# A change to a kernel

A Trainium2 kernel in raw Bass. Each change is traced through the code before it is run; then its result is given, and at the end why.

## The inputs

From the reference program:

~~~python
D_MODEL = 1024
BATCH = 1
SEQ = 512
DEPTH = 1
DEC_BATCH = 1
DEC_SEQ = 64
PAST_LEN = 256
EPS = 1e-6
F32 = jnp.float32
CHUNK = 64
N_PAST_CHUNKS = 8
BAND = (N_PAST_CHUNKS + 1) * CHUNK
WINDOW = N_PAST_CHUNKS * CHUNK
H_A = 8
DH_A = 64
WIDTH_A = H_A * DH_A
REL_CLIP = 128
H_B = 4
DK_B = 32
DV_B = 64
WIDTH_B = H_B * DV_B
GATE_RANK = 16
GATE_TAU = 16.0
H_C = 4
P_C = 64
WIDTH_C = H_C * P_C
N_GROUPS_C = 2
D_STATE = 64
CONV_W = 4
CONV_CH = WIDTH_C + 2 * N_GROUPS_C * D_STATE
D_MIX = WIDTH_A + WIDTH_B + WIDTH_C
IN_SPLIT = (WIDTH_A, WIDTH_A, WIDTH_A,
            H_B * DK_B, H_B * DK_B, WIDTH_B, GATE_RANK, WIDTH_B,
            WIDTH_C, CONV_CH, H_C)
IN_COLS = sum(IN_SPLIT)
N_EXPERT_GROUPS = 4
EXPERTS_PER_GROUP = 4
N_EXPERTS = N_EXPERT_GROUPS * EXPERTS_PER_GROUP
TOP_K_IN_GROUP = 2
D_EXPERT = 256
kernel_name = 'hybrid_streaming_encoder_step'
~~~

The reference program's inputs, by name, type and shape:

~~~text
x_prompt: float32 [1, 512, 1024]
x_sample: float32 [1, 64, 1024]
cache_k_a: float32 [1, 1, 256, 8, 64]
cache_v_a: float32 [1, 1, 256, 8, 64]
state_gla: float32 [1, 1, 4, 32, 64]
state_conv: float32 [1, 1, 3, 512]
state_ssm: float32 [1, 1, 4, 64, 64]
norm1_w: float32 [1, 1024]
w_in: float32 [1, 1024, 3092]
rel_bias_table: float32 [1, 8, 257]
gla_w_gate_up: float32 [1, 16, 128]
gla_b_gate: float32 [1, 128]
gla_norm_w: float32 [1, 64]
ssm_conv_w: float32 [1, 4, 512]
ssm_conv_b: float32 [1, 512]
ssm_dt_bias: float32 [1, 4]
ssm_a_log: float32 [1, 4]
ssm_d: float32 [1, 4]
ssm_norm_w: float32 [1, 256]
w_out: float32 [1, 1024, 1024]
norm2_w: float32 [1, 1024]
router_group_w: float32 [1, 1024, 4]
router_group_b: float32 [1, 4]
router_expert_w: float32 [1, 1024, 16]
router_expert_b: float32 [1, 16]
exp_w_gate: float32 [1, 16, 1024, 256]
exp_w_up: float32 [1, 16, 1024, 256]
exp_w_down: float32 [1, 16, 256, 1024]
final_norm_w: float32 [1024]
~~~

## The kernel

This version passes the check below. Parts that the changes do not touch are left out, as marked.

~~~python
from contextlib import ExitStack
import concourse.bass as bass
import numpy as np
from concourse import mybir
from concourse.alu_op_type import AluOpType as ALU
ACT = mybir.ActivationFunctionType
AX = mybir.AxisListType
F32 = mybir.dt.float32
I32 = mybir.dt.int32
U32 = mybir.dt.uint32
BF16 = mybir.dt.bfloat16
P = 128
def encoder_layer(nc, ins, outs):
    (x_prompt, x_sample, cache_k, cache_v, state_gla, state_conv, state_ssm, norm1_w, w_in, rel_table,
     gate_up, b_gate, gla_norm_w, conv_w, conv_b, dt_bias, a_log, d_skip, ssm_norm_w, w_out, norm2_w,
     rg_w, rg_b, re_w, re_b, exp_gate, exp_up, exp_down, final_w) = ins
    (y_prompt, y_sample, o_pk, o_pv, o_pg, o_pc, o_ps, o_sk, o_sv, o_sg, o_sc, o_ss) = outs
    D = x_prompt.shape[2]
    SEQ, DEC = x_prompt.shape[1], x_sample.shape[1]
    KD = D // P
    NT = SEQ // P + 1
    TOK = SEQ + DEC
    ROWS = [P] * (NT - 1) + [DEC]
    T0 = [P * i for i in range(NT)]
    HA, DH = cache_k.shape[3], cache_k.shape[4]
    WA = HA * DH
# ... lines 27 to 30 left out
    NE, _, FE = exp_gate.shape[1:]
    NG = rg_w.shape[2]
# ... lines 33 to 37 left out
    CAP = P
# ... lines 39 to 53 left out
    with ExitStack() as ctx:
        sems = {}
        def S(name):
            if name not in sems:
                sems[name] = ctx.enter_context(nc.semaphore(name))
            return sems[name]
        place = [0]
        def sb(name, shape, dt=F32, at=None):
            size = int(np.prod(shape[1:])) * mybir.dt.size(dt)
            size += (-size) % 32
            if at is None:
                at = place[0]
                place[0] += size
            return nc.alloc_sbuf_tensor_at(name, shape, dt, offset=base + at), at, at + size
# ... lines 68 to 70 left out
        wring, _, _ = sb("weight_ring", [P, NSLOT, KD * SLOT_W])
        down, down_at, down_end = sb("down_ring", [P, 2, FE // P * D])
        ident, _, _ = sb("ident", [P, P])
        triu, _, _ = sb("triu", [P, P])
        striu, _, _ = sb("striu", [P, P])
        ones, _, _ = sb("ones", [P, P])
        par, _, _ = sb("params_T", [P, 64])
        small, _, _ = sb("small", [P, 256])
        hT, hT_at, hT_end = sb("hT", [P, KD, TOK])
        mixT, mixT_at, e = sb("mixT", [P, KD, TOK])
        cso, _, e = sb("conv_state_out", [4, 2, CH], at=mixT_at)
        sto, _, e = sb("ssd_state_out", [PC, 2, 2 * P], at=e)
        assert e <= mixT_at + 4 * WA // P * TOK
        iot, _, e = sb("iota", [P, 2, P], I32, at=mixT_at + 4 * WA // P * TOK)
        lvf, _, e = sb("level_compare", [P, 3, P], at=e)
        prow, _, e = sb("params_rows", [64, P], at=e)
        gth, _, e = sb("gates_tanh", [P, 2, 512], at=e)
        assert e <= mixT_at + 4 * KD * TOK
        stage, stage_at, _ = sb("stage", [P, 2, D])
        mixer_at = place[0]
        kB, _, _ = sb("gla_kT", [P, TOK])
        qB, _, _ = sb("gla_qT", [P, TOK])
        bcum, _, _ = sb("gla_b", [P, TOK])
        wup, _, _ = sb("gla_w_up", [RANK, HB * DK])
        qbd, _, _ = sb("gla_q_blocks", [P, HB, P])
        qE, _, _ = sb("gla_q_decayed", [P, 2, HB, P])
        kE, _, _ = sb("gla_k_decayed", [P, 2, P])
        dif, _, _ = sb("gla_exponents", [P, 2, P])
        att, _, _ = sb("gla_scores", [P, HB, P])
        qs, _, _ = sb("gla_q_from_start", [P, P])
        kd, _, _ = sb("gla_k_to_end", [P, P])
        kdn, _, _ = sb("gla_k_to_end_nat", [P, P])
        Sg, _, _ = sb("gla_state", [P, 2, HB, DV])
        bv, _, _ = sb("gla_v", [P, NT, HB * DV])
        ogz, _, _ = sb("gates", [P, NT, HB * DV + HC * PC])
        lmask, _, _ = sb("level_masks", [P, 8, P], mybir.dt.uint8)
        gv, _, _ = sb("gla_o", [P, HB * DV])
        gt, _, _ = sb("gla_o_tmp", [P, HB * DV])
        xpre, _, e = sb("conv_in", [P, CH // P, TOK + 6], at=down_at)
# ... lines 110 to 115 stand in the diff
        xdt, _, _ = sb("ssd_x_dt", [P, HC, PC])
        xw, _, _ = sb("ssd_x_w", [P, HC, PC])
        xD, _, _ = sb("ssd_x_skip", [P, HC, PC])
        hst, _, _ = sb("ssd_state", [P, 2, 2, PC])
        yv, _, _ = sb("ssd_y", [P, HC * PC])
        yt, _, _ = sb("ssd_tmp", [P, HC * PC])
        xc, xc_at, xc_end = sb("conv_out", [P, CH // P, TOK + 4])
        ckT, _, e = sb("att_cached_kT", [P, WA // P, PAST], at=xc_at)
        cv, _, e = sb("att_cached_v", [P, PAST // P, WA], at=e)
        assert e <= xc_end
        qT, qT_at, _ = sb("att_qT", [P, WA // P, TOK])
        kT, kT_at, kT_end = sb("att_kT", [P, WA // P, TOK])
        V, _, _ = sb("att_v", [P, NT, WA])
        mixer_end = place[0]
        rtab, _, _ = sb("bias_table", [HA, 2 * CLIP + 1], at=qT_at)
        xrel, _, e = sb("bias_table_long", [HA, 384], at=qT_at + 1056)
        gtmp, _, e = sb("gla_tmp", [P, 2, TOK], at=kT_at)
        lrT, _, e = sb("gla_lowrank", [RANK, TOK], at=e)
        assert e <= kT_end
        bias, _, e = sb("att_bias", [P, HA, 2 * P], at=hT_at)
        Pm, _, e = sb("att_p", [P, 2, 512], at=e)
# ... lines 137 to 159 stand in the diff
        moe_end = e
        rw, _, _ = sb("router_w", [P, KD, NG + NE])
        rb, _, _ = sb("router_b", [P, NG + NE])
        desc, _, _ = sb("router_order", [P, 4])
        ebase, _, _ = sb("expert_base", [P, NE])
        ri, _, _ = sb("router_index", [P, 64], I32)
        slot_i, _, _ = sb("slot_iota_i", [P, CAP], I32)
        slot_f, _, _ = sb("slot_iota", [P, CAP])
        zmap, _, _ = sb("zero_map", [P, ROUNDS * SPAN // P], I32)
        dtw, _, _ = sb("dt_work", [P, 10, NT * HC])
        assert moe_end <= mixer_end, (moe_end, mixer_end)
        assert base + place[0] <= nc.sbuf_usable_end
        A_SSQ, A_MS, A_RS, A_MH = 0, 8, 16, 24
# ... lines 173 to 180 left out
        bank = [ctx.enter_context(nc.psum_tensor(f"bank{b}", [P, 512], F32)) for b in range(8)]
        relpos_d = nc.dram_tensor("relative_bias", [HA, 384], F32, kind="Internal").ap()
        h2_d = nc.dram_tensor("h2_rows", [TOK, D], F32, kind="Internal").ap()
        map_d = nc.dram_tensor("slot_tokens", [ROUNDS * SPAN, 1], I32, kind="Internal").ap()
        y_d = nc.dram_tensor("slot_outputs", [ROUNDS * SPAN, D], F32, kind="Internal").ap()
# ... lines 186 to 190 left out
        def tile_x(i, lo=0, hi=None):
            hi = D if hi is None else hi
            return x_prompt[0, T0[i]:T0[i] + P, lo:hi] if i < NT - 1 else x_sample[0, :, lo:hi]
        groups = [(C_BQ, 512), (C_LR, RANK + 512), (C_XBC, CH), (C_Q, WA), (C_K, WA), (C_V, WA)]
        G_B, G_LR, G_XBC, G_Q, G_K, G_V, G_WO0, G_WO1, G_EXP = range(9)
        def ring(g, width):
            return wring[:, g % NSLOT, 0:KD * width].rearrange("p (k c) -> p k c", k=KD)
        def w_done(g):
# ... lines 199 to 204 stand in the diff
        def seq(i):
            return i // (NT - 1)
        def nkeys(i):
            return T0[i] + P if i < NT - 1 else PAST + DEC
        def cols(i):
            c = T0[i] + (3 if i == NT - 1 else 0)
            return slice(c, c + ROWS[i])
        lev_key = [("lev", i, n) for i in range(NT) for n in range(len(levels(i)) - 1)]
        n_lev = [sum(len(levels(j)) for j in range(i)) for i in range(NT + 1)]
        def full(eng, key):
            b, n, _ = fills[key]
            eng.wait_ge(S(f"bank{b}_full"), n)
            return bank[b]
        def filled(eng, key):
            full(eng, key)
        def drained(eng, key):
            b, _, n = fills[key]
            eng.wait_ge(S(f"bank{b}_free"), n)
        def free(ins, key):
            ins.then_inc(S(f"bank{fills[key][0]}_free"), 1)
        @block.tensor
        def _(pe):
            mm, tr = nc.tensor.matmul, nc.tensor.transpose
            def fill(key, b):
                if count[b] > 0:
                    pe.wait_ge(S(f"bank{b}_free"), count[b])
                count[b] += 1
                full_count[b] += 1
                fills[key] = (b, full_count[b], count[b])
                return bank[b]
            def done(ins, key):
                ins.then_inc(S(f"bank{fills[key][0]}_full"), 1)
# ... lines 237 to 239 left out
            done(tr(o[:, 0:NPAR], prow[0:NPAR, :], ident[0:NPAR, 0:NPAR]), "par")
# ... lines 241 to 264 left out
            def landed(g):
                pe.wait_ge(S(f"w{g % NSLOT}_in"), w_done(g))
# ... lines 267 to 447 left out
            pe.wait_ge(S("conv_out"), 4)
            pe.wait_ge(S("zeroed"), 1)
# ... lines 450 to 475 left out
            def scores(n):
                i, h = divmod(n, HA)
                r, j, p0 = ROWS[i], h // 2, (h % 2) * DH
                if n == (NT - 1) * HA:
                    pe.wait_ge(S("cached_v_in"), 16)
                q = qT[p0:p0 + DH, j, T0[i]:T0[i] + r]
                o = fill(("S", n), 4 + h % 2)
                if i < NT - 1:
                    last = mm(o[0:r, 0:nkeys(i)], q, kT[p0:p0 + DH, j, 0:nkeys(i)], start=True, stop=True)
                else:
                    mm(o[0:r, 0:PAST], q, ckT[p0:p0 + DH, j, :], start=True, stop=True)
                    last = mm(o[0:r, PAST:PAST + DEC], q, kT[p0:p0 + DH, j, SEQ:TOK], start=True, stop=True)
                done(last, ("S", n))
            def weigh(n):
                i, h = divmod(n, HA)
# ... lines 491 to 495 left out
                for c, w_ in blocks:
                    last = tr(o[0:w_, (c // P) * r:(c // P) * r + r], Pm[0:r, n % 2, c:c + w_], ident[0:r, 0:r])
                done(last, ("PT", n))
            def values(n):
                i, h = divmod(n, HA)
# ... lines 501 to 507 left out
                for c, w_ in blocks:
                    b = c // P
                    if i < NT - 1:
                        v = V[0:w_, b, h * DH:(h + 1) * DH]
                    else:
                        v = cv[0:w_, b, h * DH:(h + 1) * DH] if c < PAST else V[0:w_, NT - 1, h * DH:(h + 1) * DH]
                    last = mm(bank[i % 2][0:r, h * DH:(h + 1) * DH], PT[0:w_, n % 2, b * r:(b + 1) * r], v,
                              start=(b == 0), stop=(b == len(blocks) - 1))
                last.then_inc(S("pv"), 1)
# ... lines 517 to 572 stand in the diff
                r = ROWS[i]
                for j in range(i):
                    mm(o[0:r, i * NE:(i + 1) * NE], ones_b[:, 0:r], picked[:, j, :], start=(j == 0), stop=False)
                last = mm(o[0:r, i * NE:(i + 1) * NE], before_b[0:r, 0:r], picked[0:r, i, :], start=(i == 0), stop=True)
            done(last, "pos")
            o = fill("tot", 2)
            for i in range(NT):
                r = ROWS[i]
                last = mm(o[:, 0:NE], ones_b[0:r, :], picked[0:r, i, :], start=(i == 0), stop=(i == NT - 1))
            done(last, "tot")
            def expert_ids(e):
# ... lines 584 to 587 left out
                for i in range(NT):
                    r = ROWS[i]
                    last = mm(o[:, 0:2], onehot[0:r, e % 2, i, :], tokid[0:r, i, :], start=(i == 0), stop=(i == NT - 1))
                done(last, ("ids", e))
            def expert_in(e):
                pe.wait_ge(S(f"xg{e % 2}_in"), 16 * (e // 2 + 1))
                for hf in range(2):
                    o = fill(("xgT", e, hf), hf)
                    for k in range(4):
                        last = tr(o[:, k * CAP:(k + 1) * CAP], xg[:, e % 2, (4 * hf + k) * P:(4 * hf + k + 1) * P], ident[:, :])
                    done(last, ("xgT", e, hf))
            def expert_up(e):
                g = G_EXP + e
                pe.wait_ge(S(f"w{g % NSLOT}_in"), w_done(g))
                drained(pe, ("xgT", e, 0))
                drained(pe, ("xgT", e, 1))
                w = wring[:, g % NSLOT, 0:2 * KD * FE].rearrange("p (u k f) -> p k u f", u=2, k=KD)
                o = fill(("gu", e), 2 + e % 2)
                for k in range(KD):
                    last = mm(o[:, :], xgT[:, e % 2, k, :], w[:, k], start=(k == 0), stop=(k == KD - 1))
# ... lines 608 to 614 left out
            def expert_down(e):
                drained(pe, ("hT", e))
                pe.wait_ge(S(f"down{e % 2}_in"), 16 * (e // 2 + 1))
# ... lines 618 to 667 left out
        def _(sp):
            def load(dst, src, sem):
                sp.dma_start(dst, src).then_inc(S(sem), 16)
# ... lines 671 to 684 left out
            for i in range(2, NT):
                filled(sp, ("xT", i - 2, 1))
                load(stage[0:ROWS[i], i % 2, :], tile_x(i), f"x{i % 2}_in")
            load(rtab[:, :], rel_table[0], "table_in")
            bc = lambda a, r: a.broadcast_to([P, r])
            load(small[:, A_AL:A_AL + HC], bc(a_log, HC), "ssd_params_in")
            load(small[:, A_DTB:A_DTB + HC], bc(dt_bias, HC), "ssd_params_in")
            load(small[:, A_D:A_D + HC], bc(d_skip, HC), "ssd_params_in")
            load(wup[:, :], gate_up[0], "wup_in")
            for h in range(HC):
                at = (2 * (h % 2) + h // 2) * NS
                load(yt[0:PC, at:at + NS], state_ssm[0, 0, h], "state_in")
            for g in (1, 2):
                c, w = groups[g]
                load(ring(g, w), w_in[0, :, c:c + w].rearrange("(k p) c -> p k c", p=P), f"w{g}_in")
            sp.wait_ge(S("zeroed"), 1)
            for h in range(HB):
                load(Sg[h * DK:(h + 1) * DK, 1, h, :], state_gla[0, 0, h], "gla_state_in")
            load(map_d.rearrange("(p c) one -> p (c one)", p=P), zmap[:, :], "map_zero")
            load(rw[:, :, 0:NG], rg_w[0].rearrange("(k p) c -> p k c", p=P), "router_w_in")
            load(rw[:, :, NG:NG + NE], re_w[0].rearrange("(k p) c -> p k c", p=P), "router_w_in")
            load(rb[:, 0:NG], bc(rg_b, NG), "router_b_in")
            load(rb[:, NG:NG + NE], bc(re_b, NE), "router_b_in")
            filled(sp, ("xT", NT - 1, 1))
            load(stage[:, :, 0:WA], cache_k[0, 0].rearrange("(c p) h d -> p c (h d)", p=P), "cached_k_in")
            last_use = {G_B: ("bv", NT - 1), G_LR: ("ogz", NT - 1), G_XBC: ("xbc", 3, 1), G_Q: ("q", 7), G_K: ("k", 7),
                        G_V: ("v", NT - 1), G_WO0: ("wo", NT - 1, 0), G_WO1: ("wo", NT - 1, 1)}
            for g in (G_Q, G_K, G_V, G_WO0, G_WO1):
                filled(sp, last_use[g - NSLOT])
                src = (w_in[0, :, groups[g][0]:groups[g][0] + WA] if g <= G_V
                       else w_out[0, :, (g - G_WO0) * 512:(g - G_WO0 + 1) * 512])
                load(ring(g, 512), src.rearrange("(k p) c -> p k c", p=P), f"w{g % NSLOT}_in")
            sp.wait_ge(S("bias_in"), 16)
            sp.wait_ge(S("cached_v_in"), 16)
            drained(sp, ("goT", NT - 1))
            drained(sp, ("syT", NT - 1))
            drained(sp, ("stT", 1))
            sp.wait_ge(S("states_out"), 16 * (2 * HB + 4 + 2))
            for i in range(NT):
# ... lines 724 to 741 stand in the diff
            with sp.If(fullest > CAP):
                with sp.Fori(0, MORE) as t:
                    dst = wring[:, 0, 0:2 * KD * FE].rearrange("p (u k f) -> p u k f", u=2, k=KD)
                    e = t % NE
                    for u, w in ((0, exp_gate), (1, exp_up)):
                        sp.dma_start(dst[:, u], w[0, bass.ds(e, 1)].rearrange("o (k p) f -> p (o k) f", p=P)
                                     ).then_inc(S("more_w"), 16)
                    sp.dma_start(down[:, 0, :].rearrange("p (j d) -> p j d", j=FE // P),
                                 exp_down[0, bass.ds(e, 1)].rearrange("o (j p) d -> p (o j) d", p=P)
                                 ).then_inc(S("more_w"), 16)
                    sp.wait_ge(S("more_y"), t + 1)
                    sp.sem_inc(S("more_y_seen"), 1)
            sp.nop()
        @block.gpsimd
        def _(pool):
            chain = [0]
            def link(ins):
                chain[0] += 1
                ins.then_inc(S("pool_chain"), 1)
                pool.wait_ge(S("pool_chain"), chain[0])
            g = nc.gpsimd
            link(g.memset(ones[:, :], 1.0))
            link(g.affine_select(out=triu[:, :], in_=ones[:, :], pattern=[[1, P]], compare_op=ALU.is_ge, fill=0.0,
                                 base=0, channel_multiplier=-1))
            link(g.affine_select(out=striu[:, :], in_=ones[:, :], pattern=[[1, P]], compare_op=ALU.is_gt, fill=0.0,
                                 base=0, channel_multiplier=-1))
            g.tensor_tensor(ident[:, :], triu[:, :], striu[:, :], ALU.subtract).then_inc(S("consts"), 1)
# ... lines 769 to 782 left out
            g.iota(ri[:, 40:44], pattern=[[-1, 4]], base=4, channel_multiplier=0).then_inc(S("zeroed"), 1)
            pool.wait_ge(S("zeroed"), 1)
            def inv_rms(col, out, n, rows, need, count, sem):
# ... lines 786 to 831 left out
            for e in range(NE):
# ... lines 833 to 835 left out
                g.indirect_dma_start(out=xg[:, e % 2, :], out_offset=None, in_=h2_d,
                                     in_offset=bass.IndirectOffsetOnAxis(ap=ri[:, 16 + e:17 + e].bitcast(U32), axis=0)
                                     ).then_inc(S(f"xg{e % 2}_in"), 16)
            def combine(slots):
                for i in range(NT):
# ... lines 841 to 843 left out
                    for k, dst in ((0, xg[0:r, i % 2, :]), (1, xgT[0:r, i % 2, :, :].rearrange("p k c -> p (k c)"))):
                        index = ri[0:r, k * NT + i:k * NT + i + 1].bitcast(U32)
                        g.indirect_dma_start(out=dst, out_offset=None, in_=slots,
                                             in_offset=bass.IndirectOffsetOnAxis(ap=index, axis=0)
                                             ).then_inc(S(f"yg{i % 2}_in"), 16)
# ... lines 849 to 856 left out
            with pool.If(fullest > CAP):
                pool.wait_ge(S("slots"), 1)
                pool.wait_ge(S("map_zero"), 16)
                for k in range(2):
                    for i in range(NT):
                        r = ROWS[i]
                        index = ri[0:r, k * NT + i:k * NT + i + 1].bitcast(U32)
                        g.indirect_dma_start(out=map_d, out_offset=bass.IndirectOffsetOnAxis(ap=index, axis=0),
                                             in_=ri[0:r, 32 + i:33 + i], in_offset=None).then_inc(S("map_written"), 16)
                pool.wait_ge(S("map_written"), 16 * 2 * NT)
                with pool.Fori(0, MORE) as t:
                    g.dma_start(ri[:, 61:62], map_d[bass.ds(t * CAP + SPAN, CAP), :]).then_inc(S("more_ids"), 16)
# ... lines 869 to 880 left out
        def _(act):
            a = nc.scalar.activation
            own = [0]
            def link(ins):
                own[0] += 1
                ins.then_inc(S("act_chain"), 1)
                act.wait_ge(S("act_chain"), own[0])
            def store(dst, src, sem):
                act.dma_start(dst, src).then_inc(S(sem), 16)
            def squares(i, rows, src, dump, sem):
                if i:
                    act.wait_ge(S(sem), i)
                a(dump, src, ACT.Square, accum_out=small[0:rows, A_SSQ + i:A_SSQ + i + 1]).then_inc(S(sem), 1)
            full(act, "par")
            free(a(par[:, 0:NPAR], bank[4][:, 0:NPAR], ACT.Copy), "par")
            for i in range(NT):
                r = ROWS[i]
                act.wait_ge(S(f"x{i % 2}_in"), 16 * (i // 2 + 1))
# ... lines 899 to 906 left out
            act.wait_ge(S("zeroed"), 1)
# ... lines 908 to 934 left out
            a(xpre[:, :, SEQ + 3:SEQ + 6], par[:, GCS:GCS + 12].rearrange("p (t j) -> p j t", j=4),
              ACT.Copy).then_inc(S("conv_state_placed"), 1)
            moved = [0]
            def move(key):
# ... lines 939 to 952 left out
                else:
                    dst = o_pk[0, 0, at] if n < NT - 1 else o_sk[0, 0]
                    src, sem = stage[0:r, n % 2, WA:2 * WA], f"k_out{n % 2}"
# ... lines 956 to 959 left out
                store(dst.rearrange("t h d -> t (h d)"), src, sem)
# ... lines 961 to 968 left out
            def tanh(j):
                act.wait_ge(S("conv_sum"), j + 1)
                if j:
                    act.wait_ge(S("conv_out"), j)
# ... lines 973 to 987 left out
            for i in range(NT):
# ... lines 989 to 1009 left out
                free(a(xnat[0:r, :], bank[2][0:r, 0:3 * P], ACT.Copy), ("xn", i))
# ... lines 1011 to 1018 left out
                free(a(kdn[0:r, :], bank[1][0:r, 0:P], ACT.Copy), ("kdT", i))
                full_mix(("go", i))
                free(a(gv[0:r, :], bank[7][0:r, 0:HB * DV], ACT.Copy), ("go", i))
                for key, b, c, kt in ((("goT", i), 7, (GGN, GGN), WA // P), (("syT", i), 2, (GSN, GSN + 1), WA // P + 2)):
                    full_mix(key)
                    a(mixT[:, kt, t0:t1], bank[b][:, 0:r], ACT.Copy, scale=par[:, c[0]:c[0] + 1])
                    free(a(mixT[:, kt + 1, t0:t1], bank[b][:, r:2 * r], ACT.Copy, scale=par[:, c[1]:c[1] + 1]), key)
                if i >= NT - 2:
                    s = seq(i)
                    drained(act, ("gkv", i))
                    for h in range(HB):
                        store((o_pg, o_sg)[s][0, 0, h], Sg[h * DK:(h + 1) * DK, s, h, :], "states_out")
            for s in range(2):
                full_mix(("stT", s))
                free(a(sto[:, s, :], bank[2][0:PC, 0:2 * P], ACT.Copy), ("stT", s))
                drained(act, ("stT", s))
                o = (o_ps, o_ss)[s][0, 0].rearrange("(g j) p n -> j p g n", j=2)
                for j in range(2):
                    store(o[j], sto[:, s, j * P:(j + 1) * P].rearrange("p (g n) -> p g n", g=2), "states_out")
            filled(act, ("stT", 1))
            act.dma_start(cv[:, :, :], cache_v[0, 0].rearrange("(c p) h d -> p c (h d)", p=P)).then_inc(S("cached_v_in"), 16)
            for c in range(PAST // P):
# ... lines 1041 to 1048 stand in the diff
                    act.wait_ge(S("negmax"), n + 1)
                    if n >= 2:
                        filled(act, ("PT", n - 2))
# ... lines 1052 to 1058 stand in the diff
                    full(act, ("PT", m))
                    if m >= 2:
                        act.wait_ge(S("pv"), m - 1)
                    src, nb, rest = bank[6 + m % 2], nk // P, nk % P
# ... lines 1063 to 1078 stand in the diff
            a(rt[:, R_V, :, 0:1], rt[:, R_V, :, 0:1], ACT.Exp).then_inc(S("router_exp"), 1)
            for e in range(-1, NE + 1):
                if 0 <= e < NE:
                    full(act, ("gu", e))
                    if e >= 2:
                        drained(act, ("gu", e - 2))
                    a(sg[:, e % 2, :], bank[2 + e % 2][:, 0:FE], ACT.Silu).then_inc(S("silu"), 1)
                if e >= 1:
                    d = e - 1
                    full(act, ("hT", d))
                    free(a(hidT[:, d % 2, :, :],
                           bank[4 + d % 2][:, 0:FE // P * CAP].rearrange("p (j c) -> p j c", j=FE // P), ACT.Copy),
                         ("hT", d))
                if e + 1 < NE:
                    full(act, ("xgT", e + 1, 0))
                    free(a(xgT[:, (e + 1) % 2, 0:4, :], bank[0][:, :].rearrange("p (k c) -> p k c", k=4), ACT.Copy),
                         ("xgT", e + 1, 0))
                if e >= 1:
                    if d >= 2:
                        act.wait_ge(S(f"y_out{d % 2}"), 16 * (d // 2))
                    full(act, ("ye", d, 0))
                    free(a(ye[:, d % 2, 0:512], bank[6][:, :], ACT.Copy), ("ye", d, 0))
                    drained(act, ("ye", d, 0))
                    drained(act, ("ye", d, 1))
                    store(y_d[d * CAP:(d + 1) * CAP, :], ye[:, d % 2, :], f"y_out{d % 2}")
            act.wait_ge(S("max_count"), 1)
            fullest = act.value_load(ri[0:1, 60:61], min_val=0, max_val=TOK)
            act.wait_ge(S("y_out0"), 16 * (NE // 2))
            act.wait_ge(S("y_out1"), 16 * (NE // 2))
            with act.If(fullest > CAP):
                with act.Fori(0, MORE) as t:
                    act.wait_ge(S("more_turned"), t + 1)
                    a(xgT[:, 0, 0:4, :], bank[0][:, :].rearrange("p (k c) -> p k c", k=4), ACT.Copy)
                    a(xgT[:, 0, 4:8, :], bank[1][:, :].rearrange("p (k c) -> p k c", k=4), ACT.Copy).then_inc(S("more_xT"), 1)
                    act.wait_ge(S("more_up"), t + 1)
                    a(sg[:, 0, :], bank[2][:, 0:FE], ACT.Silu).then_inc(S("more_silu"), 1)
                    act.wait_ge(S("more_hidden_turned"), t + 1)
                    a(hidT[:, 0, :, :], bank[4][:, 0:FE // P * CAP].rearrange("p (j c) -> p j c", j=FE // P),
                      ACT.Copy).then_inc(S("more_hiddenT"), 1)
                    act.wait_ge(S("more_down"), t + 1)
                    a(ye[:, 0, 0:512], bank[6][:, :], ACT.Copy)
                    a(ye[:, 0, 512:1024], bank[7][:, :], ACT.Copy).then_inc(S("more_y"), 1)
# ... lines 1121 to 1142 left out
        def _(dve):
            v = nc.vector
            chain = [0]
            def link(ins):
                chain[0] += 1
                ins.then_inc(S("dve_chain"), 1)
                dve.wait_ge(S("dve_chain"), chain[0])
            def col(c, n=1, rows=P):
                return small[0:rows, c:c + n]
            def mean(ssq, ms, n, rows, over, sem):
                v.tensor_scalar(col(ms, n, rows), col(ssq, n, rows), 1.0 / over, EPS, ALU.mult, ALU.add).then_inc(S(sem), 1)
# ... lines 1154 to 1197 left out
            v.tensor_scalar(dtw[:, 3, :], dtw[:, 2, :], 1.0, None, ALU.add).then_inc(S("dt_w"), 1)
# ... lines 1199 to 1209 left out
            v.tensor_tensor(col(A_A, NT * HC).rearrange("p (i h) -> p i h", i=NT),
                            col(A_DT, NT * HC).rearrange("p (i h) -> p i h", i=NT),
                            col(A_NA, HC).unsqueeze(1).broadcast_to([P, NT, HC]), ALU.mult).then_inc(S("a_ready"), 1)
            for i in range(NT):
                r = ROWS[i]
                dve.wait_ge(S("gates_tanh"), i + 1)
                v.scalar_tensor_tensor(out=ogz[0:r, i, :], in0=gth[0:r, i % 2, :], scalar=1.0, in1=ogz[0:r, i, :],
                                       op0=ALU.add, op1=ALU.mult).then_inc(S("gates"), 1)
# ... lines 1218 to 1224 left out
            for i in range(NT):
                r = ROWS[i]
                v.tensor_tensor_scan(bcum[:, T0[i]:T0[i] + r], ones[:, 0:r], gtmp[:, 0, T0[i]:T0[i] + r], 0.0,
                                     ALU.mult, ALU.add).then_inc(S("gla_b"), 1)
# ... lines 1229 to 1231 left out
            def conv_silu(j):
                dve.wait_ge(S("conv_tanh"), j + 1)
                v.scalar_tensor_tensor(out=xc[:, j, 0:L], in0=thx[:, 0:L], scalar=1.0, in1=ctmp[:, j % 2, 0:L],
                                       op0=ALU.add, op1=ALU.mult).then_inc(S("conv_out"), 1)
            for j in range(4):
# ... lines 1237 to 1241 left out
                if j >= 2:
                    dve.wait_ge(S("conv_out"), j - 1)
# ... lines 1244 to 1257 left out
            for i in range(NT):
# ... lines 1259 to 1315 left out
                v.tensor_tensor(col(A_W, HC, r), col(A_W, HC, r), col(A_DT + i * HC, HC, r), ALU.mult).then_inc(S("ssd_w"), 1)
# ... lines 1317 to 1338 left out
                v.tensor_tensor(yt[0:r, :], yt[0:r, :], xD[0:r, :, :].rearrange("p h c -> p (h c)"),
                                ALU.add).then_inc(S("ssd_sum"), 1)
# ... lines 1341 to 1347 left out
                mean(A_YS, A_YS, 2, r, HC * PC // 2, "ssd_mean")
                drained(dve, ("go", i))
                link(v.tensor_tensor(gt[0:r, :], gv[0:r, :], gv[0:r, :], ALU.mult))
                link(v.tensor_reduce(col(A_GS, HB, r), gt[0:r, :].rearrange("p (h c) -> p h c", h=HB), AX.X, ALU.add))
                mean(A_GS, A_GS, HB, r, DV, "gla_mean")
                o = full(dve, ("gkv", i))
                for h in range(HB):
                    p0, p1 = h * DK, (h + 1) * DK
                    ins = v.scalar_tensor_tensor(out=Sg[p0:p1, seq(i), h, :], in0=Sg[p0:p1, seq(i), h, :],
                                                 scalar=small[p0:p1, A_EBL:A_EBL + 1], in1=o[p0:p1, h * DV:(h + 1) * DV],
                                                 op0=ALU.mult, op1=ALU.add)
                free(ins, ("gkv", i))
                dve.wait_ge(S("gla_rms"), i + 1)
                link(v.tensor_tensor(gv[0:r, :].rearrange("p (h c) -> p h c", h=HB),
                                     gv[0:r, :].rearrange("p (h c) -> p h c", h=HB),
                                     col(A_GR, HB, r).unsqueeze(2).broadcast_to([r, HB, DV]), ALU.mult))
                v.tensor_tensor(gv[0:r, :], gv[0:r, :], ogz[0:r, i, 0:HB * DV], ALU.mult).then_inc(S("gla_gated"), 1)
                dve.wait_ge(S("ssd_rms"), i + 1)
                v.tensor_tensor(yv[0:r, :].rearrange("p (g c) -> p g c", g=2),
                                yv[0:r, :].rearrange("p (g c) -> p g c", g=2),
                                col(A_YR, 2, r).unsqueeze(2).broadcast_to([r, 2, HC * PC // 2]),
# ... lines 1369 to 1371 left out
            def att_norm(i):
                r = ROWS[i]
                if i == 0:
                    dve.wait_ge(S("states_out"), 16 * (2 + 2 * HB + 4))
                dve.wait_ge(S("pv"), HA * (i + 1))
                c = A_SUM + (i % 2) * HA
                link(v.reciprocal(col(A_RSUM + (i % 2) * HA, HA, r), col(c, HA, r)))
                o = bank[i % 2]
                free(v.tensor_tensor(attn[0:r, i % 2, :].rearrange("p (h d) -> p h d", h=HA),
                                     o[0:r, :].rearrange("p (h d) -> p h d", h=HA),
                                     col(A_RSUM + (i % 2) * HA, HA, r).unsqueeze(2).broadcast_to([r, HA, DH]), ALU.mult),
                     ("ao", i))
            def att_out(i):
                r = ROWS[i]
# ... lines 1386 to 1393 stand in the diff
                    if i == NT - 1:
                        link(v.tensor_tensor(o[0:r, P:nk], o[0:r, P:nk], bias[0:r, h, 2 * P - 1:P // 2 - 1:-1], ALU.add))
                    else:
# ... lines 1397 to 1438 stand in the diff
            def over(x, n):
                return x.broadcast_to([P, NT, n])
            def first_max(x, m, one_hot):
                link(v.tensor_reduce(m, x, AX.X, ALU.max))
                link(v.tensor_tensor(R(R_EQ), x, over(m, 4), ALU.is_equal))
                link(v.tensor_tensor(R(R_EQ), R(R_EQ), desc[:, :].unsqueeze(1).broadcast_to([P, NT, 4]), ALU.mult))
                link(v.tensor_reduce(rt[:, R_X, :, 0:1], R(R_EQ), AX.X, ALU.max))
                link(v.tensor_tensor(one_hot, R(R_EQ), over(rt[:, R_X, :, 0:1], 4), ALU.is_equal))
            G = lgt[:, :, 0:NG]
# ... lines 1448 to 1451 left out
            link(v.tensor_tensor(rt[:, R_TMP, :, :].rearrange("p i (g j) -> p i g j", g=NG),
                                 lgt[:, :, NG:].rearrange("p i (g j) -> p i g j", g=NG),
                                 R(R_OHG).unsqueeze(3).broadcast_to([P, NT, NG, EG]), ALU.mult))
            for i in range(NT):
                ins = v.tensor_reduce(rt[:, R_SEL, i, 0:4], rt[:, R_TMP, i, :].rearrange("p (g j) -> p j g", g=NG), AX.X, ALU.add)
            link(ins)
            first_max(R(R_SEL), VM1, R(R_K1))
            link(v.scalar_tensor_tensor(out=R(R_L2), in0=R(R_K1), scalar=NEG, in1=R(R_SEL), op0=ALU.mult, op1=ALU.add))
# ... lines 1460 to 1462 left out
            for k, a_ in ((R_K1, R_A1), (R_K2, R_A2)):
                for i in range(NT):
                    ins = v.tensor_tensor(rt[:, a_, i, :].rearrange("p (g j) -> p g j", g=NG),
                                          rt[:, R_OHG, i, 0:4].unsqueeze(2).broadcast_to([P, NG, EG]),
                                          rt[:, k, i, 0:4].unsqueeze(1).broadcast_to([P, NG, EG]), ALU.mult)
            link(ins)
            v.tensor_tensor(picked[:, :, :], R(R_A1, NE), R(R_A2, NE), ALU.add).then_inc(S("picks"), 1)
            dve.wait_ge(S("picks"), 1)
            o = full(dve, "pos")
# ... lines 1472 to 1478 left out
            def mark_slots(e):
# ... lines 1480 to 1483 left out
                v.tensor_tensor(onehot[:, e % 2, :, :], slot_f[:, :].unsqueeze(1).broadcast_to([P, NT, CAP]),
                                place_e[:, :, e:e + 1].broadcast_to([P, NT, CAP]), ALU.is_equal).then_inc(S("slot_one_hot"), 1)
# ... lines 1486 to 1520 left out
            v.tensor_copy(ri[:, 60:61], col(A_MAX)).then_inc(S("max_count"), 1)
# ... lines 1522 to 1543 left out
            with dve.If(fullest > CAP):
                with dve.Fori(0, MORE) as t:
                    dve.wait_ge(S("more_silu"), t + 1)
                    v.tensor_tensor(hid[:, 0, :], bank[2][:, FE:2 * FE], sg[:, 0, :], ALU.mult).then_inc(S("more_hidden"), 1)
# ... lines 1548 to 1557 left out
            for i in range(NT):
                r = ROWS[i]
                dve.wait_ge(S(f"yg{i % 2}_in"), 32 * (i // 2 + 1))
                link(v.scalar_tensor_tensor(out=x1[0:r, i, :], in0=xg[0:r, i % 2, :], scalar=rt[0:r, R_V, i, 2:3],
                                            in1=x1[0:r, i, :], op0=ALU.mult, op1=ALU.add))
                v.scalar_tensor_tensor(out=x1[0:r, i, :], in0=xgT[0:r, i % 2, :, :].rearrange("p k c -> p (k c)"),
                                       scalar=rt[0:r, R_V, i, 3:4], in1=x1[0:r, i, :], op0=ALU.mult,
                                       op1=ALU.add).then_inc(S("combined"), 1)
# ... lines 1566 to 1585 left out
    db, dec, _ = sh['x_sample']
    depth, _, _, ha, dh = sh['cache_k_a']
# ... lines 1588 to 1597 left out
~~~

## The check

Each version is built for the chip and then run in the instruction-level simulator with its race detector on. The run must end, and the outputs must be finite and agree with the reference within bounds. A version can fail by a data race, a semaphore race, a deadlock, NaN or inf, wrong values, a read of memory that it has not written, or a refusal by the build. The simulator fills memory that was never written with NaN and refuses most reads of bytes that still belong to an earlier tile.

## Change 1, to the kernel above

~~~diff
--- before.py
+++ after.py
@@ -110,6 +110,8 @@
         ctmp, _, e = sb("conv_sum", [P, 2, TOK + 4], at=e + (-e) % 32)
         thx, _, e = sb("conv_tanh", [P, TOK + 4], at=e + (-e) % 32)
         assert e <= down_end
+        h2T, _, e = sb("h2T", [P, 2, KD, P], at=down_at + 4 * (FE // P) * D)
+        assert e <= down_end
         xnat, _, _ = sb("xB_nat", [P, 3 * P])
         dec, _, _ = sb("ssd_decay", [P, HC, P])
         cbm, _, _ = sb("ssd_cb", [P, 2, P])
@@ -137,23 +139,25 @@
         PT, _, e = sb("att_pT", [P, 2, 512], at=e)
         assert e <= hT_end
         x1, _, e = sb("x1", [P, NT, D], at=mixer_at)
-        attn, _, _ = sb("att_out", [P, 2, WA], at=e)
         h2, _, e = sb("h2", [P, 2, D], at=e)
         w2b, _, e = sb("norm2_b", [P, D], at=e)
         wfb, _, e = sb("final_b", [P, D], at=e)
+        attn, _, e2 = sb("att_out", [P, 2, WA], at=e)
+        dump, _, e2 = sb("norm2_squares", [P, D], at=e2)
+        xg, _, e = sb("expert_x", [P, 2, D], at=e)
+        assert e2 <= e
+        lgt, _, e = sb("router_logits", [P, NT, NG + NE], at=e)
+        ones_b, _, e = sb("ones_bf16", [P, P], BF16, at=e)
+        before_b, _, e = sb("earlier_bf16", [P, P], BF16, at=e)
+        tokid, _, e = sb("token_parts", [P, NT, 2], BF16, at=e)
         assert e <= xc_at, (e, xc_at)
-        xg, _, e = sb("expert_x", [P, 2, D], at=e)
         xgT, _, e = sb("expert_xT", [P, 2, KD, CAP], at=e)
         sg, _, e = sb("expert_silu", [P, 2, FE], at=e)
         hid, _, e = sb("expert_hidden", [P, 2, FE], at=e)
         hidT, _, e = sb("expert_hiddenT", [P, 2, FE // P, CAP], at=e)
         ye, _, e = sb("expert_y", [P, 2, D], at=e)
         rt, _, e = sb("router", [P, 20, NT, NE], at=e)
-        lgt, _, e = sb("router_logits", [P, NT, NG + NE], at=e)
         picked, _, e = sb("picked", [P, NT, NE], BF16, at=e)
-        ones_b, _, e = sb("ones_bf16", [P, P], BF16, at=e)
-        before_b, _, e = sb("earlier_bf16", [P, P], BF16, at=e)
-        tokid, _, e = sb("token_parts", [P, NT, 2], BF16, at=e)
         place_e, _, e = sb("place_or_none", [P, NT, NE], at=e)
         idp, _, e = sb("token_tile_start", [P, 2, 1], at=e)
         onehot, _, e = sb("slot_one_hot", [P, 2, NT, CAP], BF16, at=e)
@@ -199,6 +203,13 @@
             return sum(32 if k == G_B or k >= G_EXP else 16 for k in range(g % NSLOT, g + 1, NSLOT))
         HALF = TOK // 2
         HALVES = [slice(0, HALF), slice(HALF, TOK)]
+        NA = NT * HA
+        LAST_STEP = 17
+        WO_PARTS = {2: 3, 3: 3, 4: 2, 6: 3, 7: 3, 8: 2}
+        WO_ADD = {5: 0, 9: 1}
+        def steps_behind(n):
+            return [(i, n - 10 - HA * i) for i in range(NT) if 0 <= n - 10 - HA * i <= LAST_STEP]
+        HEADS = NA + 3 + LAST_STEP
         LEV = [64, 32, 16, 8, 4, 2, 1]
         def levels(i):
             return [m for m in LEV if 2 * m <= ROWS[i]] + [0]
@@ -517,56 +528,60 @@
             def att_mixT(i):
                 r = ROWS[i]
                 drained(pe, ("ao", i))
-                o = fill(("aoT", i), 2 + i % 2)
+                o = fill(("aoT", i), 2)
                 for j in range(4):
                     last = tr(o[:, j * r:(j + 1) * r], attn[0:r, i % 2, j * P:(j + 1) * P], ident[0:r, 0:r])
                 done(last, ("aoT", i))
-            NA = NT * HA
-            for n in range(NA + 3):
+            landed(G_WO0)
+            landed(G_WO1)
+            drained(pe, ("goT", NT - 1))
+            drained(pe, ("syT", NT - 1))
+            wo_k = {}
+            def out_proj(i, parts):
+                for _ in range(parts):
+                    hf, k = divmod(wo_k.get(i, 0), KD)
+                    if k == 0:
+                        fill(("wo", i, hf), 3)
+                        if hf == 0:
+                            drained(pe, ("aoT", i))
+                    last = mm(bank[3][0:ROWS[i], 0:512], mixT[:, k, T0[i]:T0[i] + ROWS[i]], ring(G_WO0 + hf, 512)[:, k, :],
+                              start=(k == 0), stop=(k == KD - 1))
+                    if k == KD - 1:
+                        done(last, ("wo", i, hf))
+                    wo_k[i] = wo_k.get(i, 0) + 1
+            def turn_h2(i, hf):
+                r = ROWS[i]
+                pe.wait_ge(S("h2"), i + 1)
+                o = fill(("h2T", i, hf), 2)
+                for k in range(4):
+                    last = tr(o[:, k * r:k * r + r], h2[0:r, i % 2, (4 * hf + k) * P:(4 * hf + k + 1) * P], ident[0:r, 0:r])
+                done(last, ("h2T", i, hf))
+            def logits(i):
+                r = ROWS[i]
+                drained(pe, ("h2T", i, 0))
+                drained(pe, ("h2T", i, 1))
+                if i == 0:
+                    pe.wait_ge(S("router_w_in"), 32)
+                o = fill(("lg", i), 2)
+                for k in range(KD):
+                    last = mm(o[0:r, 0:NG + NE], h2T[:, i % 2, k, 0:r], rw[:, k, :], start=(k == 0), stop=(k == KD - 1))
+                done(last, ("lg", i))
+            for n in range(HEADS):
                 if n < NA:
                     scores(n)
                 if 1 <= n <= NA:
                     weigh(n - 1)
                 if 2 <= n <= NA + 1:
                     values(n - 2)
-                if n >= 10 and (n - 10) % HA == 0 and (n - 10) // HA < NT - 1:
-                    att_mixT((n - 10) // HA)
-            att_mixT(NT - 1)
-            landed(G_WO0)
-            landed(G_WO1)
-            def out_proj(i):
-                if i == 0:
-                    drained(pe, ("goT", NT - 1))
-                    drained(pe, ("syT", NT - 1))
-                drained(pe, ("aoT", i))
-                for hf in range(2):
-                    w = ring(G_WO0 + hf, 512)
-                    fill(("wo", i, hf), hf)
-                    for k in range(KD):
-                        last = mm(bank[hf][0:ROWS[i], 0:512], mixT[:, k, T0[i]:T0[i] + ROWS[i]], w[:, k, :],
-                                  start=(k == 0), stop=(k == KD - 1))
-                    done(last, ("wo", i, hf))
-            def router(i):
-                r = ROWS[i]
-                pe.wait_ge(S("h2"), i + 1)
-                for hf in range(2):
-                    o = fill(("h2T", i, hf), 2 + hf)
-                    for k in range(4):
-                        last = tr(o[:, k * r:k * r + r], h2[0:r, i % 2, (4 * hf + k) * P:(4 * hf + k + 1) * P], ident[0:r, 0:r])
-                    done(last, ("h2T", i, hf))
-                drained(pe, ("h2T", i, 0))
-                drained(pe, ("h2T", i, 1))
-                if i == 0:
-                    pe.wait_ge(S("router_w_in"), 32)
-                o = fill(("lg", i), 4)
-                for k in range(KD):
-                    last = mm(o[0:r, 0:NG + NE], hT[:, k, T0[i]:T0[i] + r], rw[:, k, :], start=(k == 0), stop=(k == KD - 1))
-                done(last, ("lg", i))
-            for i in range(NT + 1):
-                if i < NT:
-                    out_proj(i)
-                if i >= 1:
-                    router(i - 1)
+                for i, step in steps_behind(n):
+                    if step == 0:
+                        att_mixT(i)
+                    if step in WO_PARTS:
+                        out_proj(i, WO_PARTS[step])
+                    if step in (12, 14):
+                        turn_h2(i, (step - 12) // 2)
+                    if step == 16:
+                        logits(i)
             pe.wait_ge(S("picks"), 1)
             o = fill("pos", 5)
             for i in range(NT):
@@ -724,18 +739,24 @@
                 load(x1[0:ROWS[i], i, :], tile_x(i), "x1_in_residual")
             load(w2b[:, :], bc(norm2_w, D), "norm_rows_in")
             load(wfb[:, :], final_w.rearrange("(o d) -> o d", o=1).broadcast_to([P, D]), "norm_rows_in")
+            def load_down(e):
+                load(down[:, e % 2, :].rearrange("p (j d) -> p j d", j=FE // P),
+                     exp_down[0, e].rearrange("(j p) d -> p j d", p=P), f"down{e % 2}_in")
             for e in range(NE):
                 g = G_EXP + e
                 filled(sp, last_use[g - NSLOT] if g - NSLOT in last_use else ("gu", e - NSLOT))
                 dst = wring[:, g % NSLOT, 0:2 * KD * FE].rearrange("p (u k f) -> p u k f", u=2, k=KD)
                 load(dst[:, 0], exp_gate[0, e].rearrange("(k p) f -> p k f", p=P), f"w{g % NSLOT}_in")
                 load(dst[:, 1], exp_up[0, e].rearrange("(k p) f -> p k f", p=P), f"w{g % NSLOT}_in")
+                if e == 0:
+                    sp.wait_ge(S("conv_out"), 4)
+                    load_down(0)
                 if e >= 2:
+                    if e == 2:
+                        filled(sp, ("lg", NT - 1))
+                        load_down(1)
                     filled(sp, ("ye", e - 2, 1))
-                else:
-                    sp.wait_ge(S("conv_out"), 4)
-                load(down[:, e % 2, :].rearrange("p (j d) -> p j d", j=FE // P),
-                     exp_down[0, e].rearrange("(j p) d -> p j d", p=P), f"down{e % 2}_in")
+                    load_down(e)
             sp.wait_ge(S("max_count"), 1)
             fullest = sp.value_load(ri[0:1, 60:61], min_val=0, max_val=TOK)
             drained(sp, ("ye", NE - 1, 1))
@@ -1041,8 +1062,7 @@
                 full_mix(("ckT", c))
                 free(a(ckT[:, :, c * P:(c + 1) * P], bank[(0, 6)[c]][:, :].rearrange("p (j t) -> p j t", j=4), ACT.Copy),
                      ("ckT", c))
-            NA = NT * HA
-            for n in range(NA + 1):
+            for n in range(HEADS):
                 if n < NA:
                     i, h = divmod(n, HA)
                     r, nk = ROWS[i], nkeys(i)
@@ -1052,7 +1072,7 @@
                     c = A_SUM + (i % 2) * HA + h
                     free(a(Pm[0:r, n % 2, 0:nk], bank[4 + h % 2][0:r, 0:nk], ACT.Exp,
                            bias=small[0:r, A_NM + n % 4:A_NM + n % 4 + 1], accum_out=small[0:r, c:c + 1]), ("S", n))
-                if n >= 1:
+                if 1 <= n <= NA:
                     m = n - 1
                     i, h = divmod(m, HA)
                     r, nk = ROWS[i], nkeys(i)
@@ -1063,16 +1083,21 @@
                     if rest:
                         a(PT[0:rest, m % 2, nb * r:(nb + 1) * r], src[0:rest, nb * r:(nb + 1) * r], ACT.Copy)
                     free(a(PT[:, m % 2, 0:nb * r], src[:, 0:nb * r], ACT.Copy), ("PT", m))
-            for i in range(NT):
-                r = ROWS[i]
-                drained(act, ("wo", i, 0))
-                drained(act, ("wo", i, 1))
-                squares(i, r, x1[0:r, i, :], xgT[0:r, 1, :, :].rearrange("p k c -> p (k c)"), "norm2_sq")
-                act.wait_ge(S("h2"), i + 1)
-                store(h2_d[T0[i]:T0[i] + r, :], h2[0:r, i % 2, :], f"h2_out{i % 2}")
-                full(act, ("h2T", i, 0))
-                free(a(hT[:, 0:4, T0[i]:T0[i] + r], bank[2][:, 0:4 * r].rearrange("p (k t) -> p k t", k=4), ACT.Copy),
-                     ("h2T", i, 0))
+                for i, step in steps_behind(n):
+                    r = ROWS[i]
+                    if step == 10:
+                        drained(act, ("wo", i, 0))
+                        drained(act, ("wo", i, 1))
+                        squares(i, r, x1[0:r, i, :], dump[0:r, :], "norm2_sq")
+                    if step == 12:
+                        act.wait_ge(S("h2"), i + 1)
+                        store(h2_d[T0[i]:T0[i] + r, :], h2[0:r, i % 2, :], f"h2_out{i % 2}")
+                    if step == 13:
+                        full(act, ("h2T", i, 0))
+                        if i >= 2:
+                            filled(act, ("lg", i - 2))
+                        free(a(h2T[:, i % 2, 0:4, 0:r], bank[2][:, 0:4 * r].rearrange("p (k t) -> p k t", k=4), ACT.Copy),
+                             ("h2T", i, 0))
             act.wait_ge(S("router_sub"), 1)
             a(rt[:, R_SUB, :, 0:4], rt[:, R_SUB, :, 0:4], ACT.Exp).then_inc(S("router_exp"), 1)
             act.wait_ge(S("router_sub"), 2)
@@ -1386,8 +1411,36 @@
                 o = full(dve, ("aoT", i))
                 free(v.tensor_copy(mixT[:, 0:4, T0[i]:T0[i] + r], o[:, 0:4 * r].rearrange("p (k t) -> p k t", k=4)),
                      ("aoT", i))
-            for n in range(NT * HA + 3):
-                if n < NT * HA:
+            dve.wait_ge(S("zeroed"), 1)
+            v.tensor_copy(ones_b[:, :], ones[:, :])
+            v.tensor_copy(before_b[:, :], striu[:, :])
+            v.tensor_copy(slot_f[:, :], slot_i[:, :])
+            v.tensor_copy(tokid[:, :, 0], ri[:, 32:33].broadcast_to([P, NT]))
+            for i in range(NT):
+                v.memset(tokid[:, i, 1:2], float(i))
+            v.tensor_copy(desc[:, :], ri[:, 40:44])
+            v.tensor_copy(ebase[:, :], ri[:, 48:48 + NE])
+            link(v.memset(lgt[:, :, :], 0.0))
+            def residual(i, hf):
+                if i == 0 and hf == 0:
+                    dve.wait_ge(S("x1_in_residual"), 16 * NT)
+                    dve.wait_ge(S("norm_rows_in"), 32)
+                    dve.wait_ge(S("router_b_in"), 32)
+                r = ROWS[i]
+                o = full(dve, ("wo", i, hf))
+                x = x1[0:r, i, hf * 512:(hf + 1) * 512]
+                free(v.tensor_tensor(x, x, o[0:r, :], ALU.add), ("wo", i, hf))
+            def norm2(i):
+                r = ROWS[i]
+                dve.wait_ge(S("norm2_sq"), i + 1)
+                mean(A_SSQ + i, A_MS + i, 1, r, D, "norm2_mean")
+                dve.wait_ge(S("norm2_rms"), i + 1)
+                if i >= 2:
+                    dve.wait_ge(S(f"h2_out{i % 2}"), 16 * (i // 2))
+                v.scalar_tensor_tensor(out=h2[0:r, i % 2, :], in0=x1[0:r, i, :], scalar=col(A_RS + i, 1, r),
+                                       in1=w2b[0:r, :], op0=ALU.mult, op1=ALU.mult).then_inc(S("h2"), 1)
+            for n in range(HEADS):
+                if n < NA:
                     i, h = divmod(n, HA)
                     r, nk = ROWS[i], nkeys(i)
                     o = full(dve, ("S", n))
@@ -1397,42 +1450,22 @@
                         w = min(nk, 2 * P)
                         link(v.tensor_tensor(o[0:r, nk - w:nk], o[0:r, nk - w:nk], bias[:, h, w - 1::-1], ALU.add))
                     v.tensor_reduce(col(A_NM + n % 4, 1, r), o[0:r, 0:nk], AX.X, ALU.max, negate=True).then_inc(S("negmax"), 1)
-                if n >= 10 and (n - 10) % HA == 0 and (n - 10) // HA < NT - 1:
-                    att_norm((n - 10) // HA)
-                    att_out((n - 10) // HA)
-            att_norm(NT - 1)
-            att_out(NT - 1)
-            dve.wait_ge(S("x1_in_residual"), 16 * NT)
-            dve.wait_ge(S("norm_rows_in"), 32)
-            dve.wait_ge(S("router_b_in"), 32)
-            dve.wait_ge(S("zeroed"), 1)
-            v.tensor_copy(ones_b[:, :], ones[:, :])
-            v.tensor_copy(before_b[:, :], striu[:, :])
-            v.tensor_copy(slot_f[:, :], slot_i[:, :])
-            v.tensor_copy(tokid[:, :, 0], ri[:, 32:33].broadcast_to([P, NT]))
-            for i in range(NT):
-                v.memset(tokid[:, i, 1:2], float(i))
-            v.tensor_copy(desc[:, :], ri[:, 40:44])
-            v.tensor_copy(ebase[:, :], ri[:, 48:48 + NE])
-            link(v.memset(lgt[:, :, :], 0.0))
-            for i in range(NT):
-                r = ROWS[i]
-                for hf in range(2):
-                    o = full(dve, ("wo", i, hf))
-                    x = x1[0:r, i, hf * 512:(hf + 1) * 512]
-                    free(v.tensor_tensor(x, x, o[0:r, :], ALU.add), ("wo", i, hf))
-                dve.wait_ge(S("norm2_sq"), i + 1)
-                mean(A_SSQ + i, A_MS + i, 1, r, D, "norm2_mean")
-                dve.wait_ge(S("norm2_rms"), i + 1)
-                if i >= 2:
-                    dve.wait_ge(S(f"h2_out{i % 2}"), 16 * (i // 2))
-                v.scalar_tensor_tensor(out=h2[0:r, i % 2, :], in0=x1[0:r, i, :], scalar=col(A_RS + i, 1, r),
-                                       in1=w2b[0:r, :], op0=ALU.mult, op1=ALU.mult).then_inc(S("h2"), 1)
-                o = full(dve, ("h2T", i, 1))
-                free(v.tensor_copy(hT[:, 4:8, T0[i]:T0[i] + r], o[:, 0:4 * r].rearrange("p (k t) -> p k t", k=4)),
-                     ("h2T", i, 1))
-                o = full(dve, ("lg", i))
-                free(v.tensor_tensor(lgt[0:r, i, :], o[0:r, 0:NG + NE], rb[0:r, :], ALU.add), ("lg", i))
+                for i, step in steps_behind(n):
+                    r = ROWS[i]
+                    if step == 0:
+                        att_norm(i)
+                        att_out(i)
+                    if step in WO_ADD:
+                        residual(i, WO_ADD[step])
+                    if step == 11:
+                        norm2(i)
+                    if step == 15:
+                        o = full(dve, ("h2T", i, 1))
+                        free(v.tensor_copy(h2T[:, i % 2, 4:8, 0:r], o[:, 0:4 * r].rearrange("p (k t) -> p k t", k=4)),
+                             ("h2T", i, 1))
+                    if step == 17:
+                        o = full(dve, ("lg", i))
+                        free(v.tensor_tensor(lgt[0:r, i, :], o[0:r, 0:NG + NE], rb[0:r, :], ALU.add), ("lg", i))
             drained(dve, ("lg", NT - 1))
             def R(k, n=4):
                 return rt[:, k, :, 0:n]
~~~

### Trace

1. Inventory, in diff order.
 - Layout: h2T goes at `down_at + 4 * (FE // P) * D`. attn and the new dump share bytes with xg. lgt, ones_b, before_b and tokid move below xc_at.
 - Constants: NA, LAST_STEP = 17, WO_PARTS, WO_ADD, `steps_behind`, HEADS.
 - PE: aoT is fixed to bank 2, wo to bank 3, h2T and lg to bank 2. All are interleaved with the head loop.
 - SP: down loads are reordered through `load_down`.
 - ACT: squares, h2 store and h2T copy run at steps 10, 12 and 13.
 - DVE: constants are made before the loop. att_norm/att_out run at step 0, residual at 5 and 9, norm2 at 11, h2T copy at 15, lg add at 17.

2. Sizes: KD = 8, NT = 5, HA = 8, TOK = 576, FE = 256, NA = 40, HEADS = 60. The down ring is 2*2048*4 = 16384 bytes. h2T starts at +8192 and takes 2*8*128*4 = 8192, ending exactly at down_end.

3. Does the space below xc_at suffice? From mixer_at: x1 20480, h2 to 28672, w2b to 32768, wfb to 36864. attn reaches 40960 and dump 45056. xg also ends at 45056, so `assert e2 <= e` holds. lgt (400 padded to 416) ends at 45472, ones_b at 45728, before_b at 45984, tokid at 46016. The mixer buffers before xc add up as follows: kB, qB, bcum 6912; wup 7424; qbd 9472; qE 13568; kE and dif 15616; att 17664; qs, kd, kdn 19200; Sg 21248; bv 26368; ogz 36608; lmask 37632; gv and gt 39680; xnat 41216; dec 43264; cbm 44288; xdt, xw, xD 47360; hst 48384; yv and yt 50432. So 46016 <= 50432 holds with 4416 bytes over.

4. Who used the bytes now written early? lgt, ones_b and before_b cover parts of xdt (44288 to 45312) and xw (45312 to 46336). DVE writes them ahead of the head loop. The matmuls reading xdt and xw stand in lines left out. DVE waits such as `full(dve, ("gkv", i))` precede, but the exact edge for xw is not printed, so no fault can rest on it. The constants read `ones`, `striu`, `slot_i` and `ri` behind `dve.wait_ge(S("zeroed"), 1)`, which moved with them.

5. attn (36864 to 40960) lies over lmask, gv, gt and part of xnat. `att_norm(0)` waits for `pv` at 8, which PE raises after its goT transposes. The Trainium skill's TensorE page says matmuls complete in program order, so the gv reads are over. dump is written after `drained(act, ("wo", i, 1))`, well behind the SSD matmuls. xg's gather uses slots found from picks, which follow every lg.

6. h2T over down slot 1: SP does `filled(sp, ("lg", NT - 1))` before `load_down(1)`, and slot 0 is loaded after `conv_out` 4. With NSLOT 3, experts 1 and 2 wait for wo(4,0) and wo(4,1) before overwriting the ring. Reuse of h2T slot i % 2 on ACT waits `filled(act, ("lg", i - 2))`. The DVE copy at step 15 comes after lg(i-2) was drained at that tile's step 17. These hold.

7. Schedule: tile i is at step n - 10 - 8i. First trips: n = 10 gives [(0,0)]. PE: `drained` of ao(0), `fill(("aoT", 0), 2)`. DVE: att_norm(0) waits pv 8 (values(7) ran at n = 9), then att_out(0) frees aoT. No circle.

8. wo on bank 3: parts 3+3+2 at steps 2, 3, 4 finish half 0; DVE adds it at step 5. Steps 6, 7, 8 finish half 1, added at 9. The next tile's step 2 falls at this tile's step 10, so the bank is free. ACT squares at 10 precede norm2 at 11. The Pool part of norm2_rms is left out.

9. Bank 2 within tile 0: aoT at n = 10; h2T(0,0) filled at n = 22 and freed by ACT at n = 23; h2T(0,1) filled at n = 24 and freed by DVE at n = 25; lg(0) filled at n = 26 and freed by DVE at n = 27. Tile 1's aoT falls at n = 18, before these. So far each fill finds its predecessor freed in an earlier trip.

10. What else uses bank 2 at n = 26? `steps_behind(26)` is [(0,16), (1,8), (2,0)], since 26 - 10 - 16 = 0. PE walks this in order: `logits(0)` does `fill(("lg", 0), 2)`, then out_proj(1, 2), then `att_mixT(2)`, which does `fill(("aoT", 2), 2)`. The body of fill is `pe.wait_ge(S(f"bank{b}_free"), count[b])`, where count[2] already includes lg(0). The fills of bank 2 in this loop before aoT(2) are aoT(0), aoT(1), h2T(0,0), h2T(0,1) and lg(0): five beyond the earlier base, and five frees are demanded.

11. Who supplies the fifth free? Only DVE's `if step == 17: ... free(..., ("lg", i))`, for tile 0 at n = 27. At n = 26 DVE takes no action for (0,16) or (1,8), then for (2,0) runs att_norm(2) and att_out(2). att_norm(2) needs pv 24, given by values(23) on PE at n = 25, so it passes. att_out(2) executes `o = full(dve, ("aoT", i))`, waiting for PE's aoT(2) transposes.

12. Could another path break it? PE issues those transposes only after lg(0) is freed; DVE frees lg(0) only in the next trip, after passing its wait for aoT(2). Both waits sit in in-order instruction streams, and ACT never frees lg. In the removed order lg was on bank 4 after all attention, so this circle is new.

13. Are the operations ahead of n = 26 able to proceed? scores(26), weigh(25) and values(24) on PE need ACT and DVE work of n = 25 or earlier, plus ao(1), freed at n = 18. logits(0) needs both h2T drains, done by n = 25. Both engines therefore arrive at the circle. The same pattern would recur at n = 34 and 42 for tiles 3 and 4.

14. Weighing: the space sums, operand placement and h2T reuse hold. The unprinted xw edge is only a possibility. The bank 2 circle is certain on every schedule: PE waits for lg(0)'s drain while DVE waits for aoT(2). The forecast is a deadlock in head-loop trip 26.

Verdict before the run: it deadlocks (chance of passing: 3 in 100).

### Result

The version deadlocked.

~~~text
DeadlockException: Deadlock detected!
simulate(): machine quiescent with 33 timeline(s) still parked — deadlock:
  core 0 I-1426: parked on SemWait { wait: SyncWait { sync_type: semaphore, id: 106, ant_name: Some("bank2_free"), wait_mode: sem_ge_imm, wait_value: Some(31), wait_reg: None }, receive_overhead_ns: 29 }
  core 0 I-2600: parked on SemWait { wait: SyncWait { sync_type: semaphore, id: 105, ant_name: Some("bank3_full"), wait_mode: sem_ge_imm, wait_value: Some(34), wait_reg: None }, receive_overhead_ns: 0 }
  core 0 I-2913: parked on SemWait { wait: SyncWait { sync_type: semaphore, id: 187, ant_name: Some("norm2_mean"), wait_mode: sem_ge_imm, wait_value: Some(2), wait_reg: None }, receive_overhead_ns: 35 }
[cut]
~~~

## Trying a fix

Steps 10 to 12 found it: `bank2_free` at 31 is PE's fill of aoT(2), likely 26 earlier frees plus five. The `bank3_full` and `norm2_mean` lines are likely SP and Pool stalled behind it; the rest is cut. PE must issue aoT(2) before lg(0), in DVE's draining order.

~~~diff
--- before.py
+++ after.py
@@ -574,5 +574,5 @@
                 if 2 <= n <= NA + 1:
                     values(n - 2)
-                for i, step in steps_behind(n):
+                for i, step in reversed(steps_behind(n)):
                     if step == 0:
                         att_mixT(i)
~~~

At trips 26, 34 and 42 aoT enters bank 2 first; DVE frees it in that trip, PE fills lg, and DVE frees lg in the next. No other steps eight or sixteen apart share a filled bank. The aoT free may run ahead of the h2T drains in `logits`, but is ordered after the frees they count. The main risk is the unprinted last use of xw or a fault later than trip 26. Chance of passing: 88 in 100.

The patched version passed the check.

The pass confirms the patched PE order in trips 26, 34 and 42, though the patched version was not run on a chip. It cures the circle without an added wait and keeps the interleaving and banks. The base of 26 and the SP and Pool attributions rest on left-out lines. Another place, untested, is DVE's lg addition moved to step 16, before `att_out`.

## Why change 1 failed

The rule comes from the code: each engine meets its waits in stream order, and `fill` waits for every earlier fill of its bank to be freed. PE must therefore not queue a fill ahead of another fill of the same bank when the first one's free depends on the second; here DVE frees lg(0) only after its wait for aoT(2). A chip would hang too (not run), since the Trainium skill's page on debugging hangs lists unsatisfiable waits as a cause. The old kernel kept lg on bank 4, filled after all attention.

The trace in hindsight. Steps 10 to 12 decided it, naming the right trip and the right pair of fills; their count holds. The pass of the patched version settles, for the checker, the open xw overlap of step 4 and the unprinted Pool part in step 8. Step 4 rested on left-out lines, and step 6 took NSLOT as 3 from a left-out line, though the ring order supports it. DVE's parked wait itself is not among the printed ones.

To carry over. When pipeline steps of several tiles share one PSUM bank in one loop trip, list that bank's fills in PE order beside its frees in the consumers' order. A fill must not precede another fill of that bank when its free waits, in the same consumer's stream or through another engine, for that other fill. A free in a later trip makes no circle only if its engine waits, itself or through another engine, neither for the other fill nor for anything PE issues behind it, such as the next trip's scores.
